# A change to a kernel

A Trainium2 kernel in raw Bass. Each change is traced through the code before it is run; then its result is given, and at the end why.

## The inputs

From the reference program:

~~~python
D_MODEL = 1024
BATCH = 1
SEQ = 512
DEPTH = 2
CHUNK = 64
Q_BLOCK = 128
N_MEM = 256
EPS = 1e-6
DA_HEADS = 4
DA_DIM = 64
DA_VDIM = 2 * DA_DIM
SB_HEADS = 4
SB_DIM = 64
MLA_HEADS = 4
MLA_NOPE = 64
MLA_ROPE = 32
MLA_V = 64
MLA_Q_RANK = 256
MLA_KV_RANK = 128
ROPE_THETA = 10000.0
NUM_BUCKETS = 32
MAX_DISTANCE = 128
MEM_HEADS = 4
MEM_DIM = 64
D_FF = 4 * D_MODEL
MIX_WIDTH = DA_HEADS * DA_VDIM + SB_HEADS * SB_DIM + MLA_HEADS * MLA_V
IN_SIZES = (DA_HEADS * 2 * DA_DIM, DA_HEADS * 2 * DA_DIM, DA_HEADS * DA_VDIM,
            SB_HEADS * SB_DIM, SB_HEADS * SB_DIM, SB_HEADS * SB_DIM,
            MLA_Q_RANK, MLA_KV_RANK, MLA_ROPE)
IN_COLS = sum(IN_SIZES)
HEAD_DIM = 64
N_MIXERS = 2
A_Q_HEADS = 16
A_KV_HEADS = 4
A_HALF_WINDOW = 128
B_GROUPS = ((128, 1), (512, 4), (2048, 16))
B_Q_HEADS = 8
B_KV_HEADS = 2
D_FF_2 = -(-8 * D_MODEL // (3 * 256)) * 256
A_QKV = (A_Q_HEADS + 2 * A_KV_HEADS) * HEAD_DIM
A_OUT = A_Q_HEADS * HEAD_DIM
N_B_LAYERS = DEPTH // 2
def setup_inputs(seed=0):
    out = dict(first_inputs(seed))
    for name, value in second_inputs(seed + 1).items():
        if name != "x":
            out[name + "_2"] = value
    return out
def setup_inputs(seed=0):
    import zlib
    import numpy as np
    out = dict(_drawn_inputs(seed))
    spreads = {}
    factors = {'mix_norm_g': 3.663,
     'da_q_norm_g': 8.0,
     'da_k_norm_g': 8.0,
     'da_subln_g': 8.0,
     'sb_out_g': 7.999,
     'mla_cq_norm_g': 8.0,
     'mla_ckv_norm_g': 6.316,
     'mla_q_norm_g': 8.0,
     'mla_k_norm_g': 8.0,
     'mla_out_g': 8.0,
     'memx_norm_g': 8.0,
     'mem_norm_g': 8.0,
     'mem_q_norm_g': 8.0,
     'mem_k_norm_g': 8.0,
     'ffn_norm_g': 3.57,
     'norm_mix_2': 6.577,
     'norm_ffn_2': 3.848,
     'a_sink_2': 8.0}
    for name, (base, spread) in spreads.items():
        noise = np.random.default_rng([zlib.crc32(name.encode()), seed]).standard_normal(out[name].shape)
        drawn = base * np.exp(spread * noise) if base else spread * noise
        out[name] = jnp.asarray(drawn.astype(out[name].dtype))
    for name, factor in factors.items():
        out[name] = (out[name] * factor).astype(out[name].dtype)
    return out
~~~

## The kernel

This version passes the check below. Parts that the changes do not touch are left out, as marked.

~~~python
import math
from contextlib import ExitStack
import numpy as np
import concourse.bass as bass
from concourse import mybir
F32 = mybir.dt.float32
F32R = mybir.dt.float32r
ACT = mybir.ActivationFunctionType
ALU = mybir.AluOpType
AX = mybir.AxisListType
P = 128
D = 1024
# ... lines 13 to 15 left out
LAYERS = 2
# ... lines 17 to 34 left out
FF2_CHUNKS = D_FF2 // 256
FAST = (0, 1)
FAST_FROM = 2
FAST_PANELS = len(FAST) * (FF2_CHUNKS - FAST_FROM)
# ... lines 39 to 43 left out
PANEL = 2048
PN_IN, PN_UQ, PN_OUT, PN_MQ, PN_MO, PN_FF = 2, 13, 14, 18, 19, 20
PN_KR = PN_IN + 7
PN_LAYER = PN_FF + 2 * FF_CHUNKS
PN_A = LAYERS * PN_LAYER
PN_B = PN_A + 10 + 3 * FF2_CHUNKS
PN_ALL = PN_B + 11 + 3 * FF2_CHUNKS
# ... lines 51 to 53 left out
G_B = G_A + 28 + 4 * FF2_CHUNKS
# ... lines 55 to 57 left out
F_B = F_A + 8 * FF2_CHUNKS
F_LAST = F_B + 8 * (FF2_CHUNKS - 1)
# ... lines 60 to 155 left out
        at = D_B + a * DIL_KEYS
# ... lines 157 to 161 left out
class Sems:
    def __init__(self, sem):
# ... lines 164 to 176 left out
        self.split_hi = sem("split_hi")
# ... lines 178 to 346 left out
def build(nc, t, out):
    with ExitStack() as ctx:
# ... lines 349 to 355 left out
        RAW = [sb(f"RAW{i}", [P, PANEL]) for i in range(2)]
        WH = [sb(f"WH{i}", [P, PANEL], F32R) for i in range(2)]
# ... lines 358 to 400 left out
        raw_ready = [sem(f"raw_ready{i}") for i in range(2)]
# ... lines 402 to 479 left out
        def fast_panel(w, c, z):
            return FAST_PANELS * w + (c - FAST_FROM) * len(FAST) + FAST.index(z)
        def fast_at(at):
            for w, first in enumerate((PN_A + 10, PN_B + 11)):
                c, z = divmod(at - first - 2, 3)
                if 0 <= c < FF2_CHUNKS - 1 and c + 1 >= FAST_FROM and z in FAST:
                    return z, fast_panel(w, c + 1, z)
            return None
        def quarter(z, fast, i, h):
            if fast:
# ... lines 490 to 557 left out
        def loads(at):
            pieces = {PN_B + x: 2 for x, pair in enumerate(DIL_PANELS) if pair is not None}
            for l in range(LAYERS):
                pieces.update({l * PN_LAYER + PN_KR: 5, l * PN_LAYER + PN_UQ: 6})
            return sum(pieces.get(x, 1) for x in range(at % 2, at + 1, 2))
# ... lines 563 to 597 left out
        def _(sp):
# ... lines 599 to 601 left out
            def panel(b, at, kts, width, src):
                sp.wait_ge(s.split_done, at + 1)
                sp.dma_start(RAW[b][:, 0:kts * width].rearrange("p (k c) -> p k c", k=kts),
                             src.rearrange("(k p) c -> p k c", p=P)).then_inc(raw_ready[b], 16)
# ... lines 606 to 625 left out
            for L in range(LAYERS):
# ... lines 627 to 629 left out
                for x, n in enumerate((0, 1, 2, 3, 4, 5, 9, None, 6, 7, 8)):
# ... lines 631 to 638 left out
                    raw = RAW[1][:, :].rearrange("p (k c) -> p k c", k=KT)
                    for at, c, width in [(0, 2560, P)] + [(P + MLA_ROPE * i, 2560 + P, MLA_ROPE) for i in range(4)]:
                        sp.dma_start(raw[:, :, at:at + width],
                                     t["w_in"][L, :, c:c + width].rearrange("(k p) c -> p k c", p=P)).then_inc(raw_ready[1], 16)
                sp.wait_ge(s.split_done, base + PN_UQ + 1)
                for k in range(2):
                    uq = t["w_mla_uq"][L, P * k:P * k + P, :].rearrange("p (h c) -> p h c", h=MLA_HEADS)
                    at = 384 * k
                    for c, width in ((0, HD), (HD, MLA_ROPE)):
                        sp.dma_start(RAW[1][:, at:at + MLA_HEADS * width].rearrange("p (h c) -> p h c", h=MLA_HEADS),
                                     uq[:, :, c:c + width]).then_inc(raw_ready[1], 16)
                        at += MLA_HEADS * width
                ukv = t["w_mla_ukv"][L].rearrange("p (h c) -> p h c", h=MLA_HEADS)
                for x in range(2):
                    sp.dma_start(RAW[1][:, 768 + 256 * x:1024 + 256 * x].rearrange("p (h c) -> p h c", h=MLA_HEADS),
                                 ukv[:, :, HD * x:HD * x + HD]).then_inc(raw_ready[1], 16)
# ... lines 655 to 677 left out
            def swiglu(l, first):
                def up(b, at, f0):
                    panel(b, at, KT, 256, t["ffn_w_in_2"][l, :, bass.ds(f0, 256)])
                b0 = first % 2
                for j in range(2):
                    up((b0 + j) % 2, first + j, j * D_FF2)
                with sp.Fori(0, (FF2_CHUNKS - 1) // 2) as c2:
                    for e in range(2):
                        at = c2 * 6 + (first + 2 + 3 * e)
                        for j in range(2):
                            up((b0 + e + j) % 2, at + j, c2 * 512 + ((e + 1) * 256 + j * D_FF2))
                        panel((b0 + e) % 2, at + 2, 2, D, t["ffn_w_out_2"][l, bass.ds(c2 * 512 + e * 256, 256), :])
                last = first + 3 * FF2_CHUNKS - 1
                panel(last % 2, last, 2, D, t["ffn_w_out_2"][l, D_FF2 - 256:D_FF2, :])
            for x, n in enumerate((4, 5, 0, 1, 2, 3)):
                panel((PN_A + x) % 2, PN_A + x, KT, 256, t["a_w_in_2"][0, :, 256 * n:256 * n + 256])
            for n in range(4):
                r, c = 512 * (n // 2), 512 * (n % 2)
                panel((PN_A + n) % 2, PN_A + 6 + n, 4, 512, t["a_w_out_2"][0, r:r + 512, c:c + 512])
            swiglu(0, PN_A + 10)
            for x, pair in enumerate(DIL_PANELS):
                b, at = (PN_B + x) % 2, PN_B + x
# ... lines 700 to 704 left out
                for j in range(2):
                    sp.dma_start(RAW[b][:, :].rearrange("p (k c) -> p k c", k=KT)[:, :, P * j:P * j + P],
                                 t["b_w_in_2"][0, :, P * pair[j]:P * pair[j] + P].rearrange("(k p) c -> p k c", p=P)).then_inc(raw_ready[b], 16)
            for n in range(2):
                p = PN_B + 9 + n
                panel(p % 2, p, 2, D, t["b_w_out_2"][0, 256 * n:256 * n + 256, :])
            swiglu(1, PN_B + 11)
# ... lines 712 to 718 left out
                sp.wait_ge(s.nhi, 52 + i - 1)
                store(i, 0)
                sp.wait_ge(s.f_evac, F_END + BANKS + i - 1)
                store(i, 1)
            sp.wait_ge(s.out_stored, 16 * 2 * QT)
        @block.gpsimd
        def _(pool):
            pool.sem_inc(s.split_done, 2)
            def split(at):
                b = at % 2
                pool.wait_ge(raw_ready[b], 16 * loads(at))
                if at >= 2:
                    pool.wait_ge(s.panels_begun, at + 2)
                apart(pool)
                pool.tensor_scalar(WH[b][:, :], RAW[b][:, :], 1.0, 1.0, ALU.mult, ALU.mult).then_inc(s.split_hi, 1)
                pool.wait_ge(s.split_hi, at + 1)
                pool.tensor_tensor(WL[b][:, :], RAW[b][:, :], WH[b][:, :].bitcast(F32), ALU.subtract).then_inc(s.split_done, 1)
            def split_fast(at, z, n):
                b = at % 2
                pool.wait_ge(fa.sums_hi, fa.sums_hi_0 + (4 * (n // FAST_PANELS + 1) + n + 1))
                apart(pool)
                for q in range(4):
                    c = slice(S * q, S * q + S)
                    ins = pool.tensor_tensor(w_sums_lo(z)[:, c], w_sums(z)[:, c], w_sums_hi(z)[:, c].bitcast(F32), ALU.subtract)
                ins.then_inc(s.part_lo, 1)
                pool.wait_ge(s.panels_begun, at + 2)
                pool.wait_ge(s.split_hi, at + 1)
                first = lambda x: x[:, 0:1024].rearrange("p (k i c) -> p k i c", k=4, i=2)[:, :, 0, :]
                pool.tensor_tensor(first(WL[b]), first(RAW[b]), first(WH[b]).bitcast(F32), ALU.subtract)
                for q in range(2, 4):
                    c = slice(S * q, S * q + S)
                    ins = pool.tensor_tensor(WL[b][:, c], RAW[b][:, c], WH[b][:, c].bitcast(F32), ALU.subtract)
                ins.then_inc(s.split_done, 1)
            def split_pieces(at):
                b = at % 2
# ... lines 754 to 760 stand in the diff
                    ins = pool.tensor_tensor(WL[b][:, c], RAW[b][:, c], WH[b][:, c].bitcast(F32), ALU.subtract)
                ins.then_inc(s.split_done, 1)
            def split_part(at, q, x):
                b, c = at % 2, slice(512 * q, 512 * q + 512)
                if q == 0:
                    pool.wait_ge(raw_ready[b], 16 * loads(at))
                    pool.wait_ge(s.panels_begun, at + 2)
                    apart(pool)
                pool.tensor_scalar(WH[b][:, c], RAW[b][:, c], 1.0, 1.0, ALU.mult, ALU.mult).then_inc(s.part_hi, 1)
                pool.wait_ge(s.part_hi, x + 1)
                pool.tensor_tensor(WL[b][:, c], RAW[b][:, c], WH[b][:, c].bitcast(F32), ALU.subtract).then_inc(s.part_lo, 1)
                if q == 3:
                    pool.sem_inc(s.split_hi, 1)
                    pool.wait_ge(s.part_lo, x + 1)
                    pool.sem_inc(s.split_done, 1)
            def memory_split(i):
                y, gain = MEMT[:, i, :], pa1[:, G_MEM, 1, i, :]
                pool.tensor_scalar(mem_half(1, 0, i), y, gain, 1.0, ALU.mult, ALU.mult).then_inc(s.m_hi, 1)
                pool.wait_ge(s.m_hi, KT + 2 * i + 1)
                pool.tensor_scalar(y, y, gain, 1.0, ALU.mult, ALU.mult).then_inc(s.m_hi, 1)
                pool.wait_ge(s.m_hi, KT + 2 * i + 2)
                pool.tensor_tensor(mem_half(1, 1, i), y, mem_half(1, 0, i).bitcast(F32), ALU.subtract).then_inc(s.m_lo, 1)
            for L in range(LAYERS):
                pb = L * PN_LAYER
                for n in range(PN_IN + 8):
                    split(pb + n)
                for n in range(PN_IN + 8, PN_OUT):
                    for q in range(4):
                        split_part(pb + n, q, 16 * L + 4 * (n - PN_IN - 8) + q)
                split(pb + PN_OUT)
                enter(pool, L * ST_LAYER + 2)
                pool.memset(eps_l, 0.0)
                pool.tensor_tensor(sq_ml[3], PROJ[:, 15, :], PROJ[:, 15, :], ALU.mult).then_inc(mix.rope, 1)
                pool.tensor_scalar(k_rope, PROJ[:, 15, :], PC[:, K_ROPEK, L, :], 1.0, ALU.mult, ALU.mult).then_inc(mix.rope, 1)
                for x, y in enumerate((q_rope, k_rope)):
# ... lines 796 to 802 left out
            for at in range(PN_A, PN_A + 2):
# ... lines 804 to 806 left out
            for h in range(A_Q):
# ... lines 808 to 811 left out
                if h in (1, 7):
                    split(PN_A + 2 + h // 7)
            for p in range(WIN_PAIRS + 1):
# ... lines 815 to 818 left out
                if p in win_parts:
                    x = win_parts.index(p)
                    split_part(PN_A + 4 + x // 4, x % 4, 16 * LAYERS + x)
            for at in range(PN_A + 9, PN_ALL):
                if fast_at(at):
                    split_fast(at, *fast_at(at))
                elif any(first <= at < first + 3 * FF2_CHUNKS for first in (PN_A + 10, PN_B + 11)):
# ... lines 826 to 828 left out
            for f in range(KT):
# ... lines 830 to 833 left out
                else:
                    pool.wait_ge(s.nlo, 48 + f)
                    pool.tensor_tensor(y, y, squares[f % 4][:, end_tokens(0)], ALU.add).then_inc(s.nlo, 1)
# ... lines 837 to 840 left out
        def _(pe):
# ... lines 842 to 844 left out
            def panel_t(b, at, tiles, g, bank0=0, n=S, tile_sem=None, evac=None, act=None, between=None):
# ... lines 846 to 848 left out
                first = True
                for j, (ks, m) in enumerate(tiles):
                    bank = PS[0:m, bank0 + j % BANKS, 0:n]
                    pe.wait_ge(evac, g + (j + 1))
                    for i, (col, k) in enumerate(ks):
                        end = i == len(ks) - 1
                        ins = mm(bank, WL[b][:, col:col + m], act(k, 0), start=i == 0, stop=False)
                        if first:
                            ins.then_inc(s.panels_begun, 1)
                            first = False
# ... lines 859 to 986 left out
            def units(n, scores, pt, pv, ahead=2):
                for u in range(n + ahead + 1):
                    if u < n:
                        scores(u)
                    if u > ahead:
                        pv(u - ahead - 1)
                    if ahead <= u < n + ahead:
                        pt(u - ahead)
# ... lines 995 to 1021 left out
            for f in range(KT):
                if f < 2:
                    pe.wait_ge(s.su_act, MT + 1 + f + 1)
                elif f >= 3 and f % 2:
                    pe.wait_ge(s.su_xc, BANKS + (f - 3) // 2 + 1)
                elif f >= 3:
# ... lines 1028 to 1056 left out
            for L in range(LAYERS):
# ... lines 1058 to 1366 left out
                def scores(u):
# ... lines 1368 to 1372 left out
                    elif u >= 2:
# ... lines 1374 to 1602 left out
                for x in range(2 * FF_CHUNKS):
# ... lines 1604 to 1606 left out
                    elif c < FF_CHUNKS - 1:
# ... lines 1608 to 1618 left out
            def swiglu(w, first, g0, f0, u0, norm, down_last=None):
                b0 = first % 2
                def up_fast(z, b, at, n):
# ... lines 1622 to 1630 left out
                    def normed(j, h):
# ... lines 1632 to 1642 left out
                    product(a, weight(0, 0), normed(0, 0), start=True, begun=True).then_inc(fa.products, 1)
# ... lines 1644 to 1647 left out
                    product(a, weight(0, 1), normed(1, 0))
                    pe.wait_ge(fa.combined, fa.combined_0 + (n * 4 + 1))
                    product(b22, weight_sum(2), normed_sum(2)).then_inc(fa.products, 1)
                    product(c12, weight_sum(3), normed(1, 1), start=True).then_inc(fa.products, 1)
                    product(c21, weight(1, 1), normed_sum(3), start=True).then_inc(s.g_tile, 2)
                def up(c, b, at, fast):
                    for z in range(2):
                        if fast and z in FAST:
# ... lines 1656 to 1659 left out
                            up_fast(z, (b + z) % 2, at + z, (c - FAST_FROM) * len(FAST) + (FAST_PANELS * w + FAST.index(z)))
                        elif z:
# ... lines 1662 to 1680 left out
                def chunk(c, e, b, at, fast):
                    up(c + 1, b, at, fast)
                    down(c, e, b, at + 2, c * 2 + (u0 - 64 + 4))
                panel_k(b0, first, g0, norm, halves=(norm // 8 - 2, plain_half))
                hidden_t((b0 + 1) % 2, first + 1, 3, s.ulo, u0)
                chunk(0, 0, b0, first + 2, False)
                with pe.Fori(0, (FF2_CHUNKS - 3) // 2) as c2:
                    for e in range(2):
                        chunk(c2 * 2 + (1 + e), 1 - e, (b0 + 1 + e) % 2, c2 * 6 + (first + 5 + 3 * e), True)
                c = FF2_CHUNKS - 2
                chunk(c, c % 2, (b0 + c) % 2, first + 2 + 3 * c, True)
                last = first + 3 * FF2_CHUNKS - 1
                if down_last:
                    down_last(FF2_CHUNKS - 1, 0, last % 2, last)
                else:
                    down(FF2_CHUNKS - 1, 0, last % 2, last, u0 - 64 + 2 * FF2_CHUNKS)
            enter(pe, ST_A)
            panel_k(0, PN_A, G_A, 16, halves=(0, plain_half))
            panel_s(1, PN_A + 1, G_A + 2, 2)
            panel_t(0, PN_A + 2, two_tiles(), G_A + 4, 0)
            def query_steps():
                for T in range(2, KT):
                    at = PN_A + 2 + T // 2
# ... lines 1704 to 1718 left out
            def output_steps():
                for i in range(KT):
                    at = PN_A + 6 + i // 4
# ... lines 1722 to 1802 left out
            begin(PN_A + 8)
# ... lines 1804 to 1817 left out
            panel_t(1, PN_A + 9, [([(k * 512 + j * P, k) for k in range(4)], P) for j in range(4)], G_A + 24,
# ... lines 1819 to 1823 left out
            swiglu(0, PN_A + 10, G_A + 28, F_A, 64, 24)
# ... lines 1825 to 1828 left out
            b0 = PN_B % 2
            panel_k(b0, PN_B, G_B, 32, halves=(2, residue_half))
            b = 1 - b0
            panel_t(b, PN_B + 1, two_tiles()[0:1], G_B + 2, 2)
            panel_s(b, PN_B + 1, G_B + 3, 3, col=P, n=P, begun=False)
            panel_t(b0, PN_B + 2, two_tiles(), G_B + 4)
            panel_t(b, PN_B + 3, two_tiles()[::-1], G_B + 6, 2)
            def dense_steps():
                b = (PN_B + 4) % 2
                begin(PN_B + 4)
# ... lines 1839 to 1853 left out
                for T in range(10, 18):
                    at = PN_B + T // 2
# ... lines 1856 to 1871 left out
                b = (PN_B + 9) % 2
                begin(PN_B + 9)
# ... lines 1874 to 1971 left out
            b = (PN_B + 10) % 2
            begin(PN_B + 10)
# ... lines 1974 to 2015 left out
            def down_halves(c, e, b, at):
                pe.wait_ge(s.ulo, 64 + 2 * FF2_CHUNKS + 2 * c + 4)
# ... lines 2018 to 2039 left out
            swiglu(1, PN_B + 11, G_B + 34, F_B, 64 + 2 * FF2_CHUNKS, 40, down_halves)
# ... lines 2041 to 2046 left out
        def _(act):
# ... lines 2048 to 2090 left out
            def units(n, exps, take, ahead=2, outputs=None, every=8):
                for u in range(n + ahead + 1):
                    if ahead == 1 and u < n:
                        exps(u)
                    if ahead <= u < n + ahead:
                        take(u - ahead)
                    if ahead > 1 and u < n:
                        exps(u)
                    if outputs and u > ahead and (u - ahead) % every == 0:
                        outputs((u - ahead) // every - 1)
# ... lines 2101 to 2175 left out
            for L in range(LAYERS):
# ... lines 2177 to 2204 left out
                def take_dense(x):
# ... lines 2206 to 2210 left out
                    elif x == 2:
# ... lines 2212 to 2215 left out
                    elif x in (4, 5):
                        act.wait_ge(s.g_tile, g + 12 + x + 1)
                        f(PROJ[:, 4 + x, :], PS[:, bank, :], ACT.Copy, scale=HD ** -0.5).then_inc(s.g_evac, 1)
                    elif x < 8:
# ... lines 2220 to 2349 left out
                def high_out(t):
                    act.wait_ge(me.o, L * 2 + t + 1)
                    f(U[:, 1, t, 0, :], PS[:, t, :], ACT.Copy).then_inc(me.yh, 1)
                for u in range(2 * QT + 1):
                    if u < 2 * QT:
                        tp, i = divmod(u, QT)
                        for hh in range(2):
                            act.wait_ge(me.nm, L * 8 + u + 1)
                            f(mem_p(u, hh), PS[:, 4 + 2 * (u % 2) + hh, 0:N_MEM], ACT.Exp, scale=mem_rs[:, i, 2 * tp + hh:2 * tp + hh + 1],
                              bias=mem_nm(u)[:, hh:hh + 1], accum_out=mem_l(u)[:, hh:hh + 1]).then_inc(me.e, 1)
                    if u == 2 * QT - 2:
                        high_out(0)
                    if u >= 1:
                        act.wait_ge(me.pt, L * 8 + u)
                        f(PTS[:, (u - 1) % 2, :], PS[:, 2 + (u - 1) % 2, :], ACT.Copy).then_inc(me.pc, 1)
                root_next()
                high_out(1)
                raw_high(gb + G_MO, Hh, G_FFN)
                act.wait_ge(raw.sum, L + 1)
                f(RS[:, 0, 0:P], PS[:, 7, 0:P], ACT.Sqrt, scale=1.0 / D, bias=eps).then_inc(s.nrs, 1)
                act.wait_ge(s.nbc, nn + 2)
                f(RS[:, 1, :], PS[:, 7, :], ACT.Copy).then_inc(raw.rs, 1)
                for c in range(FF_CHUNKS):
                    for j in range(2):
                        act.wait_ge(s.g_evac, gb + c * 2 + (G_FF + j + 5))
                        f(PS[:, 2 * (c % 2) + j, :], SQ[:, j, :], ACT.Square).then_inc(s.u_in, 1)
                        act.wait_ge(s.u_in, L * 32 + 2 * c + j + 1)
                        f(U[:, c % 2, j, 0, :], PS[:, 2 * (c % 2) + j, :], ACT.Copy).then_inc(s.uhi, 1)
                squares_next(nb + 8, s.f_evac, BANKS + L * F_LAYER + F_MIX + 8 * (FF_CHUNKS - 1), 7 if L == LAYERS - 1 else None)
                act.drain().then_inc(s.left_act, 1)
            def swiglu(w, first, g0, f0, u0):
                def number(z, c):
                    return (c - FAST_FROM) * len(FAST) + (FAST_PANELS * w + FAST.index(z))
                def copy_first(z, c):
                    n = number(z, c)
                    act.wait_ge(fa.products, fa.products_0 + (n * 5 + 1))
# ... lines 2386 to 2397 stand in the diff
                    act.wait_ge(s.panels_begun, c * 3 + (first + 1 + z))
                    f(WH[b][:, :], RAW[b][:, :], ACT.Copy).then_inc(s.split_hi, 1)
                def sums_high(z, c):
# ... lines 2401 to 2407 stand in the diff
                        panel_high(1, c, b0)
                    if gate_fast:
                        copy_first(0, c)
# ... lines 2411 to 2416 stand in the diff
                        act.wait_ge(s.g_tile, c * 4 + (g0 + j + 1))
                        for h in halves:
                            src = quarter(0, True, j, h) if gate_fast else PS[:, j, :]
                            dst = SQ[:, j, 256 * h:256 * h + 256] if gate_fast else SQ[:, j, :]
                            ins = f(dst, src, ACT.Silu)
                        ins.then_inc(s.r32, 1)
                    if normed:
                        for x in range(4):
# ... lines 2425 to 2434 stand in the diff
                        if value_fast:
                            act.wait_ge(s.u_in, c * 2 + (u0 + 2))
                            for h in range(2):
                                ins = f(U[:, e, j, 0, 256 * h:256 * h + 256], quarter(1, True, j, h), ACT.Copy)
                            if j:
                                ins.then_inc(s.uhi, 2)
# ... lines 2441 to 2452 stand in the diff
            for j in range(2):
                d = PROJ[:, 8 + 2 * j, :], PROJ[:, 9 + 2 * j, :]
                lo, hi = slice(0, HD), slice(HD, P)
                act.wait_ge(s.g_tile, G_A + j + 1)
                f(d[0][lo, :], PS[lo, j, :], ACT.Copy)
                f(d[0][hi, :], PS[lo, j, :], ACT.Copy)
                f(d[1][lo, :], PS[hi, j, :], ACT.Copy)
                f(d[1][hi, :], PS[hi, j, :], ACT.Copy).then_inc(s.g_evac, 1)
            for j in range(2):
                copy_fill(av[:, 2 * j:2 * j + 2, :], 2 + j, G_A + 2 + j)
            def query(T, bank):
                act.wait_ge(s.g_tile, G_A + 4 + T + 1)
                f(PROJ[:, T, :], PS[:, bank, :], ACT.Copy, scale=HD ** -0.5).then_inc(s.g_evac, 1)
            for T in range(2):
                query(T, T)
            for p in range(WIN_PAIRS + 4):
                if p >= 7 and p % QT == 3:
                    T = (p - 7) // QT
                    act.wait_ge(wa.n, T + 1)
                    f(YH[:, T, :], PS[:, 5, :], ACT.Copy).then_inc(wa.yh, 1)
                if p < WIN_PAIRS:
                    act.wait_ge(wa.sink, p + 1)
                    k0, k1 = window(p % QT)
                    for hh in range(2):
                        act.wait_ge(wa.m, 2 * p + hh + 1)
                        y = win_p(p, hh)[:, 0:1 + P * (k1 - k0)]
                        f(y, y, ACT.Exp, scale=-1.0, bias=dil_nmx(p, hh), accum_out=dil_lsum(p, hh)).then_inc(wa.e, 1)
                if 2 <= p < WIN_PAIRS + 2:
                    k0, k1 = window((p - 2) % QT)
                    act.wait_ge(wa.pt, 2 * (p - 2) + 1)
                    f(win_pt(p - 2)[:, 0, 0:P * (k1 - k0)], PS[:, 3, 0:P * (k1 - k0)], ACT.Copy).then_inc(wa.pc[0], 1)
                    if (p - 2) % QT == QT - 1:
                        act.wait_ge(wa.sp, (p - 2) // QT + 1)
                        f(dil_spread, PS[:, 3, :], ACT.Copy).then_inc(wa.pc[0], 1)
                for T in win_dense(p) if p < WIN_PAIRS else ():
                    if T < KT:
# ... lines 2489 to 2493 left out
            swiglu(0, PN_A + 10, G_A + 28, F_A, 64)
            act.dma_start(dbf[:, 0:D_ALL - D_B], t["dist"][:, D_B:D_ALL]).then_inc(s.dist_in, 16)
            squares_next(32, s.f_evac, BANKS + F_A + 8 * (FF2_CHUNKS - 1), 0)
# ... lines 2497 to 2514 left out
            for p in range(DIL_PAIRS + 4):
# ... lines 2516 to 2532 left out
                for T in dil_dense(p) if p < DIL_PAIRS else ():
                    if T < 10:
                        copy_fill(bv12[:, 2 * (T - 8):2 * (T - 8) + 2, :], 6 + T % 2, G_B + T)
                    elif T < 18:
# ... lines 2537 to 2541 left out
            swiglu(1, PN_B + 11, G_B + 34, F_B, 64 + 2 * FF2_CHUNKS)
# ... lines 2543 to 2571 left out
        def _(dve):
# ... lines 2573 to 2576 left out
            def norm(b, n, tiles, src, gain, dst=0, shift=None, order=lambda x: x):
                v.wait_ge(s.nbc, n + 1)
                for i in range(tiles + 1):
# ... lines 2580 to 2583 left out
                    if i >= 1:
# ... lines 2585 to 2589 left out
                        else:
                            v.scalar_tensor_tensor(Hl[:, dst + o, :], order(h32[:, o % 3, :]), shift(o), hi, ALU.add, ALU.subtract).then_inc(s.nlo, 1)
            def norm_halves(b, n, gain, shift, order=lambda x: x):
# ... lines 2593 to 2598 left out
                for i in range(1, KT + 1):
# ... lines 2600 to 2605 left out
                    v.scalar_tensor_tensor(Hl[:, o, :], order(half_later(o) if o else half_first), shift(o), Hh[:, o, :].bitcast(F32),
                                           ALU.add, ALU.subtract).then_inc(s.nlo, 1)
            def residual(tile, bank, tile_sem, evac, at, gate=1.0):
                v.wait_ge(tile_sem, at + 1)
                v.scalar_tensor_tensor(X[:, tile, :], PS[:, bank, :], gate, X[:, tile, :], ALU.mult, ALU.add).then_inc(evac, 1)
# ... lines 2611 to 2675 left out
            v.tensor_reduce(SM[:, SM_LAM:SM_LAM + 4], prod, AX.X, ALU.add).then_inc(s.su_lam, 1)
# ... lines 2677 to 2692 left out
            for L in range(LAYERS):
# ... lines 2694 to 2703 left out
                if L == 0:
                    v.wait_ge(s.su_act, SU_X + KT // 2 + 3)
                    for l in range(LAYERS):
                        e0 = SM_LAM + 4 + 2 * l
                        v.scalar_tensor_tensor(NLAM[:, l, :], SM[:, e0 + 1:e0 + 2], -LAM_INIT[l], SM[:, e0:e0 + 1], ALU.add, ALU.subtract)
                    v.wait_ge(s.skew, 32)
                    for m in range(8):
                        v.tensor_tensor(DB[:, m, S - P:S], DB[:, m, S - P:S], rect, ALU.add).then_inc(s.su_lam, 1)
                    v.wait_ge(s.su_lam, 10)
                pair_norms(da, L, 8, lambda x: PROJ[:, x, :], lambda x: PC[:, K_DAK if x >= 4 else K_DAQ, L, :], lambda x: 4 + x % 4)
                def biased(u):
# ... lines 2715 to 2718 left out
                    for m in range(2):
                        v.wait_ge(da.s, L * 32 + 2 * u + m + 1)
                        v.tensor_tensor_reduce(z if m else y, z if m else PS[:, u % 2, 0:n], DB[:, h * 2 + m, S - n:S], -1.0, 3e38,
                                               ALU.add, ALU.min, nmx(u % 2, 2)[:, m:m + 1]).then_inc(da.m, 1)
                def weights(u):
# ... lines 2724 to 2732 left out
                    v.scalar_tensor_tensor(y, z, r1, y, ALU.mult, ALU.add).then_inc(da.dg, 1)
# ... lines 2734 to 2753 left out
                def normed(k):
# ... lines 2755 to 2767 left out
                normed(0)
                low(0)
                normed(1)
                low(1)
                normed(2)
# ... lines 2773 to 2776 left out
                normed(3)
# ... lines 2778 to 2783 left out
                for x, y in enumerate((q_rope, k_rope)):
                    v.wait_ge(s.f_evac, BANKS + fb + 5 + x + 1)
                    v.wait_ge(mix.cos, L * 2 + x + 1)
                    v.tensor_tensor(y, y, PROJ[:, x, :], ALU.add).then_inc(mix.sin, 1)
                psf = PS[:, :, :].rearrange("p a n -> p (a n)")
                def softplus(tp):
                    it = L * 2 + tp
                    for hh in range(2):
                        v.wait_ge(mix.x, it * 6 + 4 + hh + 1)
                        y = sb_head(ATT, hh)
                        v.scalar_tensor_tensor(y, sb_head(psf, hh), 0.0, y, ALU.max, ALU.add).then_inc(mix.sp, 1)
                    for hh in range(2):
# ... lines 2796 to 2798 left out
                        v.tensor_tensor(last, SP(hh, 2)[:, P:2 * P], SP(hh, 3), ALU.add).then_inc(mix.sp, 1)
                        v.tensor_tensor(both[0], SP(hh, 1)[:, P:2 * P], SP(hh, 2)[:, 0:P], ALU.add).then_inc(mix.sp, 1)
                        v.wait_ge(mix.sp, it * 8 + 3 + 3 * hh)
                        v.tensor_tensor(both[1], SP(hh, 1)[:, 2 * P:3 * P], last, ALU.add).then_inc(mix.sp, 1)
# ... lines 2803 to 2832 left out
                for u in range(2 * QT):
                    if u + 2 < 2 * QT:
                        greatest_logits(u + 2)
                    if u in (2, 3):
                        normed(2 + u)
# ... lines 2838 to 2846 left out
                normed(6)
                low(6)
                token_inverse(TN_YC + 1)
                normed(7)
# ... lines 2851 to 2908 left out
                def ada(h):
# ... lines 2910 to 2914 left out
                    for k in range(KT):
                        by = SM[:, SM_C + k:SM_C + k + 1]
                        if k:
                            v.wait_ge(s.ada_sum, KT * (L * ADA_HALVES + h) + k)
                            to = acc if k < KT - 1 else ada_row(h).rearrange("p (g x) -> p g x", g=2)
                            v.scalar_tensor_tensor(to, ada_pair(h, k), by, acc, ALU.mult, ALU.add).then_inc(s.ada_sum, 1)
# ... lines 2921 to 2923 left out
                for c in range(FF_CHUNKS):
# ... lines 2925 to 2930 left out
                    if 0 <= c - 2 < ADA_HALVES and (c - 2) % ADA_GROUP == ADA_GROUP - 1:
# ... lines 2932 to 2935 left out
                        else:
                            v.tensor_tensor(ada_rows, ada_rows, PS[:, 7, 0:P], ALU.add).then_inc(s.ada_add, 1)
                    if c - 2 == ADA_HALVES:
# ... lines 2939 to 2941 left out
                        v.tensor_tensor(total.rearrange("p (h j) -> p h j", j=4), mods[:, L, :].rearrange("p (h j) -> p h j", j=4), turned,
                                        ALU.add).then_inc(s.su_mod, 1)
                        v.wait_ge(s.su_mod, 9 + L)
                        v.tensor_copy(mods[:, L, :], total)
                        v.scalar_tensor_tensor(GN2[:, L, :, :], total.rearrange("p (k x) -> p k x", k=2)[:, :, 8:16], 1.0, pa2[:, :, L, :],
                                               ALU.add, ALU.mult).then_inc(s.ada_add, 1)
# ... lines 2948 to 2950 left out
            def swiglu(w, first, g0, f0, u0, gate, norm, add_last=None):
                def number(z, c):
                    return (c - FAST_FROM) * len(FAST) + (FAST_PANELS * w + FAST.index(z))
                def combine_first(z, c):
# ... lines 2955 to 2957 left out
                    v.tensor_tensor(p156(z), PS[:, 3 * z + 1, 0:256], p5_copy(z), ALU.add).then_inc(fa.combined, 1)
                def combine(z, c):
# ... lines 2960 to 2962 left out
                    v.tensor_tensor(b22, p5_copy(z), b22, ALU.add).then_inc(fa.combined, 1)
                    v.wait_ge(fa.products, fa.products_0 + (n * 5 + 5))
                    v.wait_ge(fa.combined, fa.combined_0 + (n * 4 + 1))
                    v.tensor_tensor(c12, p156(z), c12, ALU.add).then_inc(fa.combined, 1)
                    v.wait_ge(s.g_tile, c * 4 + (g0 + 2 * z + 2))
                    v.tensor_tensor(c21, p167_copy(z), c21, ALU.add).then_inc(fa.combined, 1)
                def weight_sums(z, c, at, loaded, steps):
                    if z not in FAST:
                        return
                    n = number(z, c)
                    raw_ = RAW[at % 2][:, :].rearrange("p (j k i c) -> p j k i c", j=2, k=4, i=2)
                    part = lambda i, j: raw_[:, j, :, i, :]
                    y = [w_sums(z)[:, S * x:S * x + S].rearrange("p (k c) -> p k c", k=4) for x in range(4)]
                    if 0 in steps:
                        v.wait_ge(raw_ready[at % 2], loaded)
                        v.tensor_tensor(y[0], part(1, 0), part(1, 1), ALU.add).then_inc(fa.sums, 1)
                    if 1 in steps:
                        v.tensor_tensor(y[2], part(0, 0), part(1, 0), ALU.subtract).then_inc(fa.sums, 1)
                    if 2 in steps:
                        v.wait_ge(fa.sums, fa.sums_0 + (n * 4 + (9 * (w + 1) + 1)))
                        v.tensor_tensor(y[1], y[0], part(0, 0), ALU.subtract).then_inc(fa.sums, 1)
                    if 3 in steps:
                        v.wait_ge(fa.sums, fa.sums_0 + (n * 4 + (9 * (w + 1) + 3)))
                        v.tensor_tensor(y[3], part(0, 1), y[1], ALU.subtract).then_inc(fa.sums, 1)
                def normed_sums():
                    at0 = (FAST_PANELS * 4 + 9) * w
                    v.wait_ge(s.nlo, norm + KT)
                    v.tensor_tensor(normed_full[0], Hh[:, 0, :].bitcast(F32), Hl[:, 0, :].bitcast(F32), ALU.add).then_inc(fa.sums, 1)
                    v.wait_ge(fa.sums, fa.sums_0 + (at0 + 1))
                    v.tensor_tensor(h_sums(0), normed_quarter(0, 1), normed_quarter(0, 0), ALU.subtract).then_inc(fa.sums, 1)
                    v.wait_ge(fa.sums, fa.sums_0 + (at0 + 2))
                    v.tensor_tensor(h_sums(1), normed_quarter(1, 1), h_sums(0), ALU.subtract).then_inc(fa.sums, 1)
                    v.tensor_tensor(h_sums(2), normed_quarter(1, 1), normed_quarter(0, 1), ALU.subtract).then_inc(fa.sums, 1)
                    v.wait_ge(fa.sums, fa.sums_0 + (at0 + 3))
                    v.tensor_tensor(h_sums(3), normed_quarter(1, 0), h_sums(1), ALU.subtract).then_inc(fa.sums, 1)
                def normed_sums_low():
                    for x in range(4):
                        v.wait_ge(fa.sums_hi, fa.sums_hi_0 + ((FAST_PANELS + 4) * w + x + 1))
                        v.tensor_tensor(h_sums_lo(x), h_sums(x), h_sums_hi(x).bitcast(F32), ALU.subtract).then_inc(fa.sums, 1)
                def hidden(c, e, fast, ahead=None, between=None):
                    gate_fast, value_fast = (fast and z in FAST for z in range(2))
                    if gate_fast:
# ... lines 3005 to 3013 stand in the diff
                    if value_fast:
                        v.wait_ge(fa.combined, fa.combined_0 + (number(1, c) * 4 + 4))
                    halves = range(2) if value_fast else range(1)
                    for j in range(2):
                        v.wait_ge(s.r32, c * 2 + (u0 - 64 + j + 1))
                        v.wait_ge(s.g_tile, c * 4 + (g0 + 2 + j + 1))
                        for h in halves:
                            x = quarter(1, True, j, h) if len(halves) == 2 else PS[:, 3 + j, :]
                            y = SQ[:, j, 256 * h:256 * h + 256] if len(halves) == 2 else SQ[:, j, :]
                            ins = v.tensor_tensor(x, y, x, ALU.mult)
                        if len(halves) == 1 or j:
                            ins.then_inc(s.u_in, len(halves))
                    if between:
                        between(1)
                    for j in range(2):
                        v.wait_ge(s.uhi, c * 2 + (u0 + (2 if len(halves) == 2 else j + 1)))
                        for h in halves:
                            x = quarter(1, True, j, h) if len(halves) == 2 else PS[:, 3 + j, :]
                            hi, lo = (U[:, e, j, y, 256 * h:256 * h + 256] if len(halves) == 2 else U[:, e, j, y, :] for y in range(2))
                            ins = v.tensor_tensor(lo, x, hi.bitcast(F32), ALU.subtract)
                        ins.then_inc(s.ulo, 1)
                def add(c, tiles=range(KT)):
                    for i in tiles:
                        residual(i, DOWN_BANKS[i], s.f_tile, s.f_evac, c * 8 + (f0 + i), MOD[:, gate + i:gate + i + 1])
                def chunk(c, e, fast, ahead):
                    def between(x):
                        if x:
# ... lines 3041 to 3049 stand in the diff
                    at = first + 2 + 3 * (c - 1) + z
                    return at, 16 * loads(at) if c2 is None else c2 * 48 + 16 * loads(at)
                normed_sums()
                hidden(0, 0, False)
                normed_sums_low()
                chunk(0, 1, False, [panel_loaded(2, z) for z in range(2)])
                with v.Fori(0, (FF2_CHUNKS - 3) // 2) as c2:
                    for e in range(2):
                        chunk(c2 * 2 + (1 + e), e, True, [panel_loaded(3 + e, z, c2) for z in range(2)])
                chunk(FF2_CHUNKS - 2, 0, True, None)
                (add_last or add)(FF2_CHUNKS - 1)
                v.sem_inc(s.g_evac, 4 * FF2_CHUNKS)
            enter(v, ST_A)
            norm_halves(16, 4, lambda i: GN2[:, 0, 0, i:i + 1], lambda i: MOD[:, i:i + 1])
            for p in range(WIN_PAIRS + 4):
                T = (p - 7) // QT
                if p >= 7 and p % QT == 3:
                    v.wait_ge(wa.o, T + 1)
                    v.wait_ge(wa.pc[0], win_copied(QT * T + QT - 1))
                    v.tensor_tensor(PS[:, 5, :], PS[:, 5, :], dil_spread, ALU.mult).then_inc(wa.n, 1)
                if p < WIN_PAIRS:
                    k0, k1 = window(p % QT)
                    n, d0 = P * (k1 - k0), P * (k0 - p % QT + 1)
                    if p % QT == 0:
                        v.wait_ge(wa.bias, 2 * (p // QT + 1))
                    for hh in range(2):
                        h = 2 * (p // QT) + hh
                        v.wait_ge(wa.s, 2 * p + hh + 1)
                        v.tensor_tensor_reduce(win_p(p, hh)[:, 1:1 + n], PS[:, (2 * p + hh) % 3, 0:n], win_bias(h)[:, d0:d0 + n],
                                               -1.0, NSINK[:, h, :], ALU.add, ALU.min, dil_nmx(p, hh)).then_inc(wa.m, 1)
                if p >= 7 and p % QT == 3:
                    v.wait_ge(wa.yh, T + 1)
                    v.tensor_tensor(YL[:, T, :], PS[:, 5, :], YH[:, T, :].bitcast(F32), ALU.subtract).then_inc(wa.yl, 1)
                if p >= QT and p % QT == 0:
                    q = p - QT
# ... lines 3085 to 3099 left out
            swiglu(0, PN_A + 10, G_A + 28, F_A, 64, 40, 24)
# ... lines 3101 to 3106 left out
            def dil_residual(i, bank, at):
                v.wait_ge(s.g_tile, at + 1)
                x = X[:, i, :].rearrange("p (j a) -> p j a", a=DIL)
                v.scalar_tensor_tensor(x, PS[:, bank, :].rearrange("p (a j) -> p j a", a=DIL), MOD[:, 64 + i:65 + i], x,
                                       ALU.mult, ALU.add).then_inc(s.g_evac, 1)
            for p in range(DIL_PAIRS + 4):
# ... lines 3113 to 3117 left out
                if p < DIL_PAIRS:
                    h = p // DIL * 2
                    v.wait_ge(di.s, 3 * p + 3)
                    for hh in range(2):
                        v.tensor_tensor_reduce(dil_p(p, hh), psf[:, DIL_KEYS * hh:DIL_KEYS * hh + DIL_KEYS], dil_bias(p % DIL, hh),
                                               -dil_slope(h + hh), 3e38, ALU.add, ALU.min, dil_nmx(p, hh)).then_inc(di.m, 1)
# ... lines 3124 to 3147 left out
            def squares_sum(i):
# ... lines 3149 to 3152 left out
                else:
                    v.wait_ge(s.nsum, 48 + i)
                    v.tensor_tensor(y, y, squares[i % 4][:, end_tokens(1)], ALU.add).then_inc(s.nsum, 1)
            def add_halves(c):
                for x in range(2 * KT):
                    h, i = divmod(x, KT)
                    v.wait_ge(s.f_tile, F_LAST + x + 1)
                    v.scalar_tensor_tensor(X[:, i, end_tokens(h)], PS[:, end_bank(h, i), 0:256], MOD[:, 88 + i:89 + i], X[:, i, end_tokens(h)],
                                           ALU.mult, ALU.add).then_inc(s.f_evac, 1)
# ... lines 3162 to 3167 left out
            swiglu(1, PN_B + 11, G_B + 34, F_B, 64 + 2 * FF2_CHUNKS, 88, 40, add_halves)
# ... lines 3169 to 3194 left out
~~~

## The check

Each version is built for the chip and then run in the instruction-level simulator with its race detector on. The run must end, and the outputs must be finite and agree with the reference within bounds. A version can fail by a data race, a semaphore race, a deadlock, NaN or inf, wrong values, a read of memory that it has not written, or a refusal by the build. The simulator fills memory that was never written with NaN and refuses most reads of bytes that still belong to an earlier tile.

## Change 1, to the kernel above

~~~diff
--- before.py
+++ after.py
@@ -754,7 +754,8 @@
                 pool.wait_ge(raw_ready[b], 16 * loads(at))
                 pool.wait_ge(s.panels_begun, at + 2)
                 apart(pool)
-                pool.tensor_scalar(WH[b][:, :], RAW[b][:, :], 1.0, 1.0, ALU.mult, ALU.mult).then_inc(s.split_hi, 1)
+                if 1 not in FAST or not any(at in range(first + 7, first + 3 * FF2_CHUNKS - 1, 3) for first in (PN_A + 10, PN_B + 11)):
+                    pool.tensor_scalar(WH[b][:, :], RAW[b][:, :], 1.0, 1.0, ALU.mult, ALU.mult).then_inc(s.split_hi, 1)
                 pool.wait_ge(s.split_hi, at + 1)
                 for q in range(4):
                     c = slice(S * q, S * q + S)
@@ -2386,12 +2387,10 @@
                     if z == 0:
                         act.wait_ge(s.f_evac, c * 8 + (f0 + BANKS - 8))
                     f(PS[:, 3 * z + 1, 0:256], PS[:, 3 * z, 0:256], ACT.Copy).then_inc(fa.copied, 1)
-                def copies(z, c, ahead=False):
+                def copies(z, c):
                     n = number(z, c)
                     act.wait_ge(fa.products, fa.products_0 + (n * 5 + 2))
                     f(p5_copy(z), PS[:, 3 * z + 2, 0:256], ACT.Copy).then_inc(fa.copied, 1)
-                    if ahead:
-                        sums_high(0, c + 1)
                     act.wait_ge(fa.products, fa.products_0 + (n * 5 + 4))
                     f(p167_copy(z), PS[:, 3 * z + 1, 0:256], ACT.Copy).then_inc(fa.copied, 1)
                 def panel_high(z, c, b):
@@ -2401,7 +2400,7 @@
                     if z in FAST:
                         act.wait_ge(fa.sums, fa.sums_0 + ((c - FAST_FROM) * len(FAST) * 4 + ((FAST_PANELS * w + FAST.index(z) + 1) * 4 + 9 * (w + 1))))
                         f(w_sums_hi(z), w_sums(z), ACT.Copy).then_inc(fa.sums_hi, 1)
-                def chunk(c, e, fast, ahead, normed=False):
+                def chunk(c, e, fast, ahead, normed=False, loaded=None):
                     b0 = (first + e) % 2
                     gate_fast, value_fast = (fast and z in FAST for z in range(2))
                     if value_fast:
@@ -2411,6 +2410,8 @@
                         copies(0, c)
                         act.wait_ge(fa.combined, fa.combined_0 + (number(0, c) * 4 + 4))
                     if value_fast:
+                        act.wait_ge(raw_ready[b0], loaded)
+                        panel_high(2, c, b0)
                         copy_first(1, c)
                     halves = range(2) if gate_fast else range(1)
                     for j in range(2):
@@ -2425,10 +2426,9 @@
                             act.wait_ge(fa.sums, fa.sums_0 + ((FAST_PANELS * 4 + 9) * w + x + 2))
                             f(h_sums_hi(x), h_sums(x), ACT.Copy).then_inc(fa.sums_hi, 1)
                     if value_fast:
-                        copies(1, c, ahead)
-                    elif ahead:
+                        copies(1, c)
+                    if ahead:
                         sums_high(0, c + 1)
-                    if ahead:
                         panel_high(0, c + 1, b0)
                         sums_high(1, c + 1)
                     for j in range(2):
@@ -2441,12 +2441,13 @@
                         else:
                             act.wait_ge(s.u_in, c * 2 + (u0 + j + 1))
                             f(U[:, e, j, 0, :], PS[:, 3 + j, :], ACT.Copy).then_inc(s.uhi, 1)
+                down_loads = lambda c: 16 * loads(first + 3 * c + 1)
                 chunk(0, 0, False, False, normed=True)
                 chunk(1, 1, False, True)
                 with act.Fori(0, (FF2_CHUNKS - 3) // 2) as c2:
                     for e in range(2):
-                        chunk(c2 * 2 + (2 + e), e, True, True)
-                chunk(FF2_CHUNKS - 1, 0, True, False)
+                        chunk(c2 * 2 + (2 + e), e, True, True, loaded=c2 * 48 + down_loads(2 + e))
+                chunk(FF2_CHUNKS - 1, 0, True, False, loaded=down_loads(FF2_CHUNKS - 1))
             enter(act, ST_A)
             act.dma_start(near, t["dist"][:, D_A:D_A + 3 * P]).then_inc(s.dist_in, 16)
             norm_halves(16, lambda i: MOD[:, i:i + 1])
@@ -3005,9 +3006,12 @@
                         combine_first(0, c)
                         combine(0, c)
                     if ahead:
-                        weight_sums(0, c + 1, *ahead[0], range(4))
+                        weight_sums(0, c + 1, *ahead[0], range(2))
                     if value_fast:
                         combine_first(1, c)
+                    if ahead:
+                        weight_sums(0, c + 1, *ahead[0], range(2, 4))
+                    if value_fast:
                         combine(1, c)
                     if between:
                         between(0)
@@ -3041,9 +3045,9 @@
                             add(c, range(4, 6))
                             return
                         for i in range(4):
+                            add(c, range(i, i + 1))
                             if ahead:
                                 weight_sums(1, c + 2, *ahead[1], ((0, 1), (2,), (3,), ())[i])
-                            add(c, range(i, i + 1))
                     hidden(c + 1, e, fast, ahead, between)
                     add(c, range(6, KT))
                 def panel_loaded(c, z, c2=None):
~~~

### Trace

1. The diff, hunk by hunk.
- Pool `split_pieces`: the `WH[b]` write (`split_hi` +1) is skipped for `at` in `range(first + 7, first + 3 * FF2_CHUNKS - 1, 3)`.
- ACT `copies`: loses `ahead` and its inner `sums_high(0, c + 1)`.
- ACT `chunk`: new `loaded`. When `value_fast`, it adds a wait on `raw_ready[b0]` and `panel_high(2, c, b0)` (`RAW[b0]` to `WH[b0]`, `split_hi` +1). `sums_high(0, c + 1)` now follows both copies.
- ACT calls: `down_loads = lambda c: 16 * loads(first + 3 * c + 1)`, passed as `loaded` with `c2 * 48`.
- DVE `hidden`: `weight_sums(0, ...)` is split into steps 0-1 and 2-3 around `combine_first(1, c)`.
- DVE `between`: `add(c, range(i, i + 1))` moves ahead of `weight_sums(1, c + 2, ...)`.

2. Constants. `D_FF_2` is 11 * 256 = 2816, so `FF2_CHUNKS` is 11. The counters `L * 32 + 2 * c` give `FF_CHUNKS` = 16, so `PN_LAYER` = 52, `PN_A` = 104, `first` = 114 for the first swiglu, `PN_B` = 147 and `first` = 158 for the second. Both values of `first` are even.

3. Which panels does Pool skip? For `first` = 114 they are 121, 124, ..., 145; 146 is excluded. On SP, chunk c's down panel is `at + 2` = first + 4 + 3c, so 121 is down 1 and 145 is down 9. These are nine panels.
Does ACT supply exactly these? `panel_high(z, c, b)` waits for `c * 3 + (first + 1 + z)`, which is at + 2 for at = first + 3c - 1 + z. With z = 2, at = first + 3c + 1. Calls run for c = 2 to 10, giving 121 to 145. The `split_hi` counts match.

4. Is `b0` the buffer of that panel? In ACT `chunk`, `b0 = (first + e) % 2`, and c = 2*c2 + 2 + e. For c = 2, e = 0: `b0` = 114 % 2 = 0.
The panel is 121, and 121 % 2 = 1. SP confirms it: c2 = 0, e = 1 issues `panel((b0 + e) % 2, at + 2, ...)` with at = 119, so panel 121 goes into `RAW[1]` and increments `raw_ready[1]`. Pool uses `b = at % 2` = 1.
For c = 3, e = 1: `b0` = 1 and the panel is 124, buffer 0. In general 3c + 1 has the parity of e + 1, so the right buffer is always `1 - b0`.
The existing calls do fit `b0`: `panel_high(1, c, b0)` at c = 2 is panel 120, and `panel_high(0, c + 1, b0)` is panel 122, both even. Only the new call has the other parity.

5. Does this end in wrong data, or does the wait block first? The new lines are `act.wait_ge(raw_ready[b0], loaded)` and then the copy. At c = 2 the wait is on `raw_ready[0]` with `16 * loads(121)`.
`loads` sums over `range(at % 2, at + 1, 2)`, the odd panels 1 to 121: 61 panels. `pieces` gives 5 at `PN_KR` = 9 and 61, and 6 at `PN_UQ` = 13 and 65, all odd. The total is 61 + 2 * (4 + 5) = 79, so the wait needs 1264.
The SP code matches those extras: five DMAs for the KR panel and six for the UQ panel, all incrementing `raw_ready[1]`, never `raw_ready[0]`.

6. How high can `raw_ready[0]` be? Even panels up to 120 number 61 with one load each, since the `DIL_PANELS` pieces all lie past `PN_B` = 147. That is 976; with panel 122 it is 992. Reaching 79 loads needs SP to go some sixteen even panels past 122, or at least into the `PN_B` panels.

7. Can SP run that far while ACT waits? SP's `panel` waits for `split_done` at least at + 1, with 2 preset, so panel 123 needs 124, meaning the split of panel 121 is complete.
Pool's `split_pieces(121)` no longer writes the high part. It waits `pool.wait_ge(s.split_hi, at + 1)` = 122. Splits 0 to 120 give 121. The missing increment is the one in ACT's `panel_high(2, 2, ...)`, which sits behind the blocked wait.
The cycle is: ACT needs `raw_ready[0]` at 1264, SP needs `split_done` at 124 for panel 123, Pool needs `split_hi` at 122, and that needs ACT. No later ACT `split_hi` increment can pass the blocked wait, and Pool runs its panels in order. SP stops with `raw_ready[0]` at 992 at most.

8. Does ACT reach that wait? `chunk(0, ...)` and `chunk(1, ...)` have `fast` False, so `value_fast` is False and the new lines are skipped. `chunk(2, 0, ...)` is the first trip of the `Fori`, with c2 = 0 and `loaded` = 1264. Its gate part (`copy_first(0, 2)`, `copies(0, 2)` and the wait for `combined`) needs panel 119's products, which precede panel 121. If something earlier blocked ACT, the run would still stop.

9. The opposite parity, for completeness: c = 3 would wait on `raw_ready[1]` for 16 * loads(124) = 63 loads, already passed at 79, and would then copy `RAW[1]` instead of `RAW[0]`. `WL` would then be formed from a stale `WH`, giving races and wrong values. That trip is never reached.

10. DVE reordering. Steps 2 and 3 of `weight_sums` still follow steps 0 and 1, and `fa.sums` keeps its order within the engine. `combine_first(1, c)` between them increments only `fa.combined`. The ACT `sums_high(0, c + 1)` waits for sums that DVE finishes before `combine(1, c)`, so no cycle appears there.
In `between`, `add(0, ...)` now precedes `weight_sums(1, 2)`. PE runs `down` of chunk 0 before `up(2)`, so `f_tile` does not depend on those sums. This closes.

11. Weighing. The new ACT code names the wrong buffer: the threshold counts odd panels, while the semaphore counts even ones. The 18 extra odd loads put that threshold out of reach, on every schedule, at the first fast chunk of the first swiglu. The wrong copy and its races lie behind that wait, so the forecast is a hang, with ACT, Pool and SP waiting on each other.

Verdict before the run: it deadlocks (chance of passing: 2 in 100).

### Result

The version deadlocked.

~~~text
DeadlockException: Deadlock detected!
simulate(): machine quiescent with 44 timeline(s) still parked — deadlock:
  core 0 I-12337: parked on SemWait { wait: SyncWait { sync_type: semaphore, id: 243, ant_name: Some("wa_yh"), wait_mode: sem_ge_reg, wait_value: None, wait_reg: Some("PE_tmp_12334") }, receive_overhead_ns: 29 }
  core
~~~

## Trying a fix

Steps 4 to 7 found this fault: `raw_ready[b0]` names the other buffer. The cut message shows a PE wait on semaphore 243, `wa_yh`, likely reused by the fast products and secondary. Wait and `panel_high(2, c, b0)` both need `1 - b0`; lowering `loaded` would copy wrong data.

~~~diff
--- before.py
+++ after.py
@@ -2411,6 +2411,6 @@
                         act.wait_ge(fa.combined, fa.combined_0 + (number(0, c) * 4 + 4))
                     if value_fast:
-                        act.wait_ge(raw_ready[b0], loaded)
-                        panel_high(2, c, b0)
+                        act.wait_ge(raw_ready[1 - b0], loaded)
+                        panel_high(2, c, 1 - b0)
                         copy_first(1, c)
                     halves = range(2) if gate_fast else range(1)
~~~

Panel 121 then waits on `raw_ready[1]` for 1264, which SP can reach, and ACT copies `RAW[1]` to `WH[1]`, so `split_hi` reaches 122. Each trip adds three loads per parity, matching `c2 * 48`. Panel 120 must have begun, which `copy_first(1, c)` needs too. The risk lies in the moved `add` and the later `sums_high(0, c + 1)`, whose bank waits on PE are partly left out. A pass is likely. Chance of passing: 86 in 100.

The patched version passed the check.

The run shows that changing both `b0` uses together is enough, with everything else in the change kept. Neither use was changed alone; that both are needed follows from the buffer parity in the code. The patched version was not run on a chip. It cures the fault: wait, source and destination now follow panel 121 and its successors, with no order added beyond the change's own and no part of it given up. That `wa_yh` serves the fast products is a guess at left-out lines. The moved `add` and `sums_high` were not tested alone.

## Why change 1 failed

The rule comes from the code: panel `at` lives in buffer `at % 2`, and its loads are counted on the semaphore of that same index. A down panel of a fast chunk has the parity opposite to `b0`, so ACT must name `1 - b0`. Before the change Pool's `split_pieces` wrote `WH[b]` itself, with `b = at % 2`. A chip would hang too, because this is a real semaphore cycle.

The trace in hindsight. The trace's forecast of a hang was right. Steps 4 to 7 decided it, and they hold: the buffer parity, the count 1264 against at most 992, and the cycle through Pool and SP.

The result agrees with a wait that blocks before any wrong copy is made, though the printed part of the message does not show ACT's wait. The wrong copy of step 9 was not reached, and the patched version does not have it. The pass of the patched version, which keeps the other hunks, supports step 10 on the DVE reordering in the simulator. The trace did not predict that PE would be the engine named first.

To carry over. When a copy or split moves to another engine in double-buffered code, derive the panel number and its buffer parity for the first trip, and check that the semaphore waited on counts the same panels as the threshold.
